# A change to a kernel

A Trainium2 kernel in raw Bass. Each change is traced through the code before it is run; then its result is given, and at the end why.

## The inputs

From the reference program:

~~~python
D_MODEL = 1024
BATCH = 1
SEQ = 256
DEPTH = 1
N_MEM = 256
MIX_WIDTH = D_MODEL
ML_HEADS = 4
ML_WIDTH = MIX_WIDTH // 2
ML_HEAD_DIM = ML_WIDTH // ML_HEADS
ML_CHUNK = 64
ML_CONV = 4
SWA_HEAD_DIM = 64
SWA_WIDTH = MIX_WIDTH - ML_WIDTH
SWA_HEADS = SWA_WIDTH // SWA_HEAD_DIM
SWA_KV_HEADS = SWA_HEADS // 4
SWA_GROUP = SWA_HEADS // SWA_KV_HEADS
SWA_KV_WIDTH = SWA_KV_HEADS * SWA_HEAD_DIM
WINDOW = 128
BLOCK = 128
REL_BUCKETS = 32
REL_MAX_DIST = 128
XA_HEADS = 4
XA_HEAD_DIM = D_MODEL // XA_HEADS
D_FF = 256 * ((8 * D_MODEL // 3 + 255) // 256)
FFN_CONV = 3
ALPHA = (2.0 * DEPTH) ** 0.25
BETA = (8.0 * DEPTH) ** -0.25
EPS = 1e-5
IN_SPLITS = (2 * ML_WIDTH, 3 * ML_WIDTH, 4 * ML_WIDTH, 4 * ML_WIDTH + ML_HEADS, 4 * ML_WIDTH + 2 * ML_HEADS, 4 * ML_WIDTH + 2 * ML_HEADS + SWA_WIDTH, 4 * ML_WIDTH + 2 * ML_HEADS + SWA_WIDTH + SWA_KV_WIDTH)
N_IN = IN_SPLITS[-1] + SWA_KV_WIDTH
f32 = jnp.float32
SC_WIDTH = D_MODEL // 4
SC_GROUPS = 4
SC_KERNEL = 3
def setup_inputs(seed=0):
    out = dict(first_inputs(seed))
    for name, value in second_inputs(seed + 1).items():
        if name != "x":
            out[name + "_2"] = value
    return out
def setup_inputs(seed=0):
    import zlib
    import numpy as np
    out = dict(_drawn_inputs(seed))
    spreads = {}
    factors = {'ml_conv_b': 8.0,
     'ml_i_bias': 42.468,
     'ml_norm_g': 4.99,
     'swa_sinks': 8.0,
     'ffn_conv_b': 5.156,
     'ssm_conv_b_2': 8.0,
     'ssm_d_2': 4.127,
     'ssm_norm_w_2': 5.217}
    for name, (base, spread) in spreads.items():
        noise = np.random.default_rng([zlib.crc32(name.encode()), seed]).standard_normal(out[name].shape)
        drawn = base * np.exp(spread * noise) if base else spread * noise
        out[name] = __import__('jax').numpy.asarray(drawn.astype(out[name].dtype))
    for name, factor in factors.items():
        out[name] = (out[name] * factor).astype(out[name].dtype)
    return out
~~~

## The kernel

This version passes the check below. Parts that the changes do not touch are left out, as marked.

~~~python
from contextlib import ExitStack
import numpy as np
import concourse.bass as bass
from concourse import mybir
F32 = mybir.dt.float32
F32R = mybir.dt.float32r
ALU = mybir.AluOpType
ACT = mybir.ActivationFunctionType
AX = mybir.AxisListType.X
T = 256
ALPHA = 2.0 ** 0.25
LN_EPS = 1e-5
RMS_EPS = 1e-6
BIG = 1e30
HALF = 4
NRAW = 6
NHL = 4
AHEAD = 3
VEC = {}
# ... lines 20 to 34 left out
class Queue:
    def __init__(self, sem):
        self.sem, self.n, self.todo, self.seen = sem, 0, [], {}
    def wait(self, *tokens):
        need = {}
        for t in tokens:
            if t is not None:
                k = id(t[0])
                if t[1] > self.seen.get(k, 0) and t[1] > need.get(k, (None, 0))[1]:
                    need[k] = t
        for k, (sem, v) in need.items():
            self.seen[k] = v
            self.todo.append(lambda e, s=sem, v=v: e.wait_ge(s, v))
    def do(self, fn, *tokens, inc=True):
        self.wait(*tokens)
        if not inc:
            self.todo.append(fn)
            return None
        self.n += 1
        self.todo.append(lambda e: fn(e).then_inc(self.sem, 1))
        return (self.sem, self.n)
    def now(self):
        return (self.sem, self.n)
class Bank:
    def __init__(self, ap):
        self.ap, self.free, self.held = ap, [], False
class Banks:
    def __init__(self, banks):
        self.banks, self.i = banks, 0
    def get(self):
        while True:
            b = self.banks[self.i % len(self.banks)]
            self.i += 1
            if not b.held:
                return b
def build(nc, A, out):
    with ExitStack() as ctx:
        def sb(name, cols, dt=F32):
            return ctx.enter_context(nc.sbuf_tensor(name, [128, cols], dt))
        def sem(name):
            return ctx.enter_context(nc.semaphore(name))
        PE, AC, DV, SP, GP = (Queue(sem(n)) for n in ("s_pe", "s_act", "s_dve", "s_sp", "s_pool"))
        con = sb("con", NC_)
        vec = sb("vec", NV)
        raw = sb("raw", NRAW * 1024)
# ... lines 80 to 89 stand in the diff
        FA = sb("FA", FA_N)
        SMALL = sb("small", 448)
        CB = sb("cb", 1024)
        bk = [Bank(ctx.enter_context(nc.psum_tensor(f"ps{i}", [128, 512], F32))[:, :]) for i in range(8)]
        lin, att = Banks(bk[0:3]), Banks(bk[3:8])
        ROWS = [SQ[:, i // 2, (i % 2) * T:(i % 2 + 1) * T] for i in range(4)] + [st[:, i, :] for i in range(3)]
        at = [0]
        def fa(blocks):
            v = FA[:, at[0] * 256:(at[0] + blocks) * 256]
            at[0] += blocks
            assert at[0] * 256 <= FA_N, at[0]
            return v
        def fat(blocks):
            return fa(blocks).rearrange("p (k t) -> p k t", t=T)
        def C(name, n=128, p=128):
            return con[0:p, CON[name]:CON[name] + n]
        def V(name, i=0, n=1, p=128):
            return vec[0:p, VEC[name] + i:VEC[name] + i + n]
        def act(o, i, f, *w, **kw):
            return AC.do(lambda e: e.activation(o, i, f, **kw), *w)
        def tt(o, a, b, op, *w):
            return DV.do(lambda e: e.tensor_tensor(o, a, b, op), *w)
        def ts(o, a, s1, s2, op0, op1, *w):
            if op1 is None:
                return DV.do(lambda e: e.tensor_scalar(o, a, s1, None, op0), *w)
            return DV.do(lambda e: e.tensor_scalar(o, a, s1, s2, op0, op1), *w)
        def stt(o, a, s, b, op0, op1, *w):
            return DV.do(lambda e: e.scalar_tensor_tensor(out=o, in0=a, scalar=s, in1=b, op0=op0, op1=op1), *w)
        def copy(o, i, *w):
            return DV.do(lambda e: e.tensor_copy(o, i), *w)
        def recip(o, i, *w):
            return DV.do(lambda e: e.reciprocal(o, i), *w)
        def rstd(o, v, eps, *w):
            t = ts(o, v, eps, None, ALU.add, None, *w)
            return t, recip(o, o, act(o, o, ACT.Sqrt, t))
        def mm(o, l, r, *w, start=True, stop=True, inc=False):
            return PE.do(lambda e: e.matmul(o, l, r, start=start, stop=stop, skip_group_check=True), *w, inc=inc)
# ... lines 127 to 129 left out
        def dma(o, i, *w, s=None, q=None):
# ... lines 131 to 134 left out
            q.wait(*w)
            q.todo.append(lambda e: e.dma_start(o, i).then_inc(s, 16))
# ... lines 137 to 139 left out
        t_x = t_xs[-1]
# ... lines 141 to 150 left out
        def add(key, w, c0, kt, mod=0, spread=False):
# ... lines 152 to 158 left out
        def add2(key, w, c0, key1, w1, c1, kt=8, mod=0):
# ... lines 160 to 163 left out
        def add_wide(key, w, c0, kt, mod=0):
            for k0 in range(0, kt, 2):
                part = (slice(0, 128), slice(0, 2), slice(0, 512),
# ... lines 167 to 175 left out
        for c in range(2):
            for k0 in (0, 4):
                parts = [(slice(0, 128), slice(0, 4), slice(128 * g, 128 * g + 128),
# ... lines 179 to 182 left out
        for k0 in (0, 4):
# ... lines 184 to 189 left out
        for c in range(4):
            plan.append(((("wout", c), 0), plain(w_out, 256 * c, 0, 4), 4, True))
            parts = [(slice(64 * g, 64 * g + 64), slice(0, 4), slice(0, 256),
# ... lines 193 to 241 left out
        hfree = [[] for _ in range(NHL)]
# ... lines 243 to 251 left out
        def load():
# ... lines 253 to 258 left out
            for ps, ks, cs, src in plan[i][1] if plan[i][3] is not None else ():
                rval[s] += 16
                dma(rawv(s, plan[i][3])[ps, ks, cs], src, *rfree[s], s=rsem[s])
# ... lines 262 to 265 left out
        t_vec = dma(vec[:, :], A["vecs"])
        t_con = dma(con[:, :], A["consts"])
# ... lines 268 to 274 left out
        def stage(later=False):
# ... lines 276 to 281 left out
            key, _, n, kind = plan[i]
# ... lines 283 to 286 left out
            src = rawv(s, kind)[:, 0:n, :]
            if kind:
                h = nhl[0] % NHL
                nhl[0] += 1
                hi, lo, fr = hlv(hir, h, kind)[:, 0:n, :], hlv(lor, h, kind)[:, 0:n, :], hfree[h]
                assert fr is not None, "its last reader is not issued yet"
                hfree[h] = None
            else:
                h = None
                hi, lo, fr = HIH[:, key[1]:key[1] + n, :], HIL[:, key[1]:key[1] + n, :], []
# ... lines 297 to 326 left out
        def weights(key, k0):
            i = take(key, k0)
            h, a, b = where[i]
            kind = plan[i][3]
            return h, hlv(hir, h, kind), hlv(lor, h, kind), a, b
        class Inp:
            def __init__(self, hi, lo):
                self.hi, self.lo, self.tok, self.free = hi, lo, {}, []
            def put(self, k, n, src, *w):
                a = act(self.hi[:, k:k + n, :], src, ACT.Copy, *w, *self.free)
                b = tt(self.lo[:, k:k + n, :], src, self.hi[:, k:k + n, :].bitcast(F32), ALU.subtract,
                       a, *w, *self.free)
                for j in range(k, k + n):
                    self.tok[j] = (a, b)
                return b
        def three(o, lh, ll, rh, rl, start, stop, low=None):
            mm(o, lh, rh, start=start, stop=False)
            a, b = (ll, rh), (lh, rl)
            mm(o, *a, start=False, stop=False)
            PE.wait(low)
            return PE.do(lambda e: e.matmul(o, *b, start=False, stop=stop, skip_group_check=True), inc=stop)
        def run(g):
            while True:
                try:
                    next(g)
                except StopIteration as e:
                    return e.value
        def linears(keys, kt, x, outs=None):
            return run(linears_g(keys, kt, x, outs))
        def linears_g(keys, kt, x, outs=None):
            bs = [lin.get() for _ in keys]
# ... lines 358 to 361 left out
            done = [None] * len(keys)
            for b in bs:
                PE.wait(*b.free)
            for k0 in range(0, kt, HALF):
                n = min(HALF, kt - k0)
                ws = [weights(key, k0) for key in keys]
                for k in range(n):
                    kk = k0 + k
                    last = kk == kt - 1
                    for c, (h, hi, lo, ta, tb) in enumerate(ws):
                        PE.wait(ta, tb, x.tok[kk][0])
                        if oo[c][0][1] == "t":
                            PE.wait(x.tok[kk][1])
                        for o, kind, *rest in oo[c]:
                            if kind == "f":
                                cv = rest[0]
                                done[c] = three(o, cv(hi, k), cv(lo, k), x.hi[:, kk, :], x.lo[:, kk, :], first[c], last,
                                                x.tok[kk][1])
                            else:
                                tk = slice(rest[0] * 128, rest[0] * 128 + 128)
                                cv = rest[1]
                                done[c] = three(o, x.hi[:, kk, tk], x.lo[:, kk, tk], cv(hi, k), cv(lo, k), first[c], last)
                            first[c] = False
                        if k == n - 1:
                            if not last:
                                fn = PE.todo.pop()
                                hfree[h] = [PE.do(fn)]
                            else:
                                hfree[h] = [done[c]]
                if k0 + HALF < kt:
                    yield
            return list(zip(bs, done))
        def wide_g(key, kt, x):
            bs = [lin.get() for _ in range(2)]
            done = [None] * 2
            for k0 in range(0, kt, 2):
                h, hi, lo, ta, tb = weights(key, k0)
                for k in range(2):
                    kk = k0 + k
                    PE.wait(ta, tb, *x.tok[kk])
                    for m in range(2):
                        if kk == 0:
                            PE.wait(*bs[m].free)
                        tk = slice(m * 128, m * 128 + 128)
                        done[m] = three(bs[m].ap, x.hi[:, kk, tk], x.lo[:, kk, tk], hi[:, k, :], lo[:, k, :], kk == 0, kk == kt - 1)
                hfree[h] = [PE.do(PE.todo.pop()) if done[1] is None else done[1]]
# ... lines 408 to 413 stand in the diff
            r = yield from linears_g([key], kt, x, outs)
            return r[0]
        def wide2(ap):
            return ap.rearrange("p (b t) -> p b t", t=T)
        xin = Inp(INH, INL)
        for t, (k, n) in zip(t_xs, ((0, 2), (2, 2), (4, 4))):
            xin.put(k, n, X[:, k:k + n, :], t)
            if k == 0:
                stage()
        def split(name, *w):
            src, hi, lo = vec[:, VEC[name]:VEC[name] + 64], HIH[:, 20, 0:64], HIL[:, 20, 0:64]
            a = act(hi, src, ACT.Copy, t_vec, *w)
            b = tt(lo, src, hi.bitcast(F32), ALU.subtract, a, *w)
            return (*(v.rearrange("p (k c) -> p k c", c=8) for v in (hi, lo)), (a, b))
        def conv2(o, ps, K, wname, bname, nb, i, *w):
            wv = lambda j, b: V(wname, j * nb + i + b)
            t = [None, None]
            for b in range(2):
                p = ps[:, b * T:(b + 1) * T]
                t[b] = act(o[:, b, :], p, ACT.Identity, *w, scale=wv(K - 1, b), bias=V(bname, i + b))
            t = [t[1], t[1]]
            for s in range(1, K):
                for b in range(2):
                    p = ps[:, b * T:(b + 1) * T]
                    t[b] = stt(o[:, b, s:T], p[:, 0:T - s], wv(K - 1 - s, b), o[:, b, s:T],
# ... lines 439 to 443 left out
        QK = fat(8)
        VM = fa(4).rearrange("p (m c) -> p m c", m=2)
        OG = fat(4)
        SQT = fat(4)
# ... lines 448 to 451 left out
        UC = SMALL[:, 0:8].rearrange("p (m h) -> p m h", m=2)
        def bias_table():
# ... lines 454 to 460 left out
            sv = nc.dram_tensor("toeplitz", [16, 8, 384], F32).ap()
            t = dma(sv.rearrange("r h n -> (r h) n"), gv, t, q=GP)
            ts_ = []
            for i in range(8):
                src = bass.AP(tensor=sv.tensor, offset=127 - 16 * i, ap=[[8 * 384 - 1, 16], [384, 8], [1, 256]])
# ... lines 466 to 471 left out
        wh, wl, tw = split("w_if")
        silu = None
        for c in range(4):
# ... lines 475 to 482 left out
            if c == 1:
                g = lin.get()
                PE.wait(*g.free, *tw)
# ... lines 486 to 507 left out
        mix = Inp(HIH[:, 8:16, :], HIL[:, 8:16, :])
# ... lines 509 to 511 left out
        def projections():
# ... lines 513 to 540 left out
            for c in range(2):
                two = yield from wide_g(("kv", 4 + c), 8, mem)
# ... lines 543 to 551 left out
        PE.wait(t9, t_con, *b.free)
        for m in range(2):
            t = tr(b.ap[:, 4 * m:4 * m + 4], U[:, m * 128:m * 128 + 128], con[0:4, 0:4], inc=(m == 1))
        PE.wait(t_fm)
# ... lines 556 to 560 left out
        b.free = [t_uc, t_em]
# ... lines 562 to 567 left out
        def mlstm(hp):
            AR, EM, DN = ml_arenas[hp]
            fr = t_bi
            h0 = 2 * hp
            bm = att.get()
            PE.wait(*bm.free, t10)
            for h in range(2):
                tm = mm(bm.ap[:, h * T:(h + 1) * T], con[0:4, h0 + h:h0 + h + 1].to_broadcast([4, 128]), Mx, inc=h == 1)
# ... lines 576 to 581 left out
            tw = None
            for h in range(2):
                act(AR[:, h, 0:256], AR[:, h, 0:256], ACT.Exp, a3, t_uc, *fr, scale=-1.0, bias=UC[:, 0, h0 + h:h0 + h + 1])
                tw = act(AR[:, h, 256:384], AR[:, h, 256:384], ACT.Exp, scale=-1.0, bias=UC[:, 1, h0 + h:h0 + h + 1])
            yield 1
            b0, b1 = att.get(), att.get()
            PE.wait(*t_qk.values(), *b0.free)
            for h in range(2):
                t = mm(b0.ap[:, h * T:(h + 1) * T], QK[:, 4 + h0 + h, 0:128], QK[:, h0 + h, :], inc=h == 1)
            PE.wait(*b1.free)
            for h in range(2):
                tb = mm(b1.ap[:, h * 128:(h + 1) * 128], QK[:, 4 + h0 + h, 128:256], QK[:, h0 + h, 128:256], inc=h == 1)
# ... lines 594 to 600 left out
            PE.wait(tS, t_v, *bd.free)
# ... lines 602 to 608 left out
            PE.wait(*bn.free)
            for h in range(2):
                cs = slice((h0 + h) * 128, (h0 + h + 1) * 128)
# ... lines 612 to 629 left out
            tq = act(DN, EM, ACT.Square, tc, td)
            yield 1
            bv = att.get()
            PE.wait(tq, *bv.free)
# ... lines 634 to 647 left out
        def swa(gg, at0, fr, bo):
            at[0] = at0
            LG = fa(6).rearrange("p (j n) -> p j n", j=4)
# ... lines 651 to 655 left out
            PE.wait(*b0.free, got["sq"], got["skv"])
# ... lines 657 to 661 left out
            for jj in range(2):
                b1 = att.get()
                PE.wait(*b1.free)
# ... lines 665 to 670 left out
            ta = DV.do(lambda e: e.tensor_reduce(mx[:, 0, :], LG[:, :, 0:128], AX, ALU.max), tl)
            ta = DV.do(lambda e: e.tensor_reduce(mx[:, 1, :], LG[:, :, 128:384], AX, ALU.max))
# ... lines 673 to 693 left out
            for x in range(3):
                bt = att.get()
                PE.wait(*bt.free, tpr)
                for j in range(4):
                    t = tr(bt.ap[:, j * 128:(j + 1) * 128], LG[:, j, x * 128:(x + 1) * 128], C("ident"), inc=j == 3)
                tpt = act(PT[:, x, :, :], bt.ap.rearrange("p (j q) -> p j q", j=4), ACT.Copy, t, *fr)
                bt.free = [tpt]
            yield 1
            PE.wait(tpt, *bo[0].free, *bo[1].free)
            mm(bo[0].ap[P, :], SVT[:, 0, P], PT[:, 0, :, :])
            mm(bo[1].ap[P, :], SVT[:, 0, P], PT[:, 1, :, :], start=True, stop=False)
            to = mm(bo[1].ap[P, :], SVT[:, 1, P], PT[:, 2, :, :], start=False, stop=True, inc=True)
            got["att", gg] = to
        def swa_end(bo):
            for n in range(2):
                tq = copy(SQT[:, :, n * 128:(n + 1) * 128], bo[n].ap.rearrange("p (j q) -> p j q", j=4), got["att", 0], got["att", 1])
                bo[n].free, bo[n].held = [tq], False
            mix.put(4, 4, SQT, tq)
        def rotate(gens, filler):
            gens = list(gens)
            while gens:
                for g in list(gens):
                    n = next(g, None)
                    if n is None:
                        gens.remove(g)
                    for _ in range(n or 0):
                        next(filler, None)
        fill = projections()
        rotate([mlstm(0), mlstm(1)], fill)
        fr = [PE.now(), DV.now(), AC.now()]
        bo = [att.get(), att.get()]
        for b in bo:
            b.held = True
        rotate([swa(0, tmp0, fr, bo), swa(1, base, fr, bo)], fill)
# ... lines 728 to 736 stand in the diff
        stb = {}
        sumf = [[]]
        XS_SUM = st[:, 0:2, :]
        DG = st[:, 2:4, :].rearrange("p a (m n) -> p a m n", m=2)
        SN = SMALL[:, 424:436]
        o1024 = con[:, CON["o1024"]:CON["o1024"] + 1]
        def preload(fn):
            act(SN[0:1, 11:12], con[0:1, CON["ones"]:CON["ones"] + 1], fn, t_con)
        def part(a, q, i, *w):
            b, n = stb["b"].ap, stb["n"]
            for which, v in ((0, a), (1, q)):
                if v is None:
                    continue
                PE.wait(w[which])
                for m in range(2):
                    col = (2 * which + m) * n + i
                    t = mm(b[:, col:col + 1], v[:, m * 128:(m + 1) * 128], o1024, inc=m == 1)
            return t
# ... lines 755 to 761 stand in the diff
                stb["q"], stb["m"] = q, t
                return q
            if c < 3:
                stb["q"] = tt(SQ[:, 0, :], SQ[:, 0, :], SQ[:, 1, :], ALU.add, q, stb["q"])
                sqf[1] = [stb["q"]]
                if mean:
                    prev = X[:, 0:2, :] if c == 1 else XS_SUM
                    stb["m"] = tt(XS_SUM, prev, src, ALU.add, t, stb["m"], *sumf[0])
                if c == 2:
                    tq = tt(SQ[:, 0, 0:T], SQ[:, 0, 0:T], SQ[:, 0, T:2 * T], ALU.add, stb["q"])
                    tm = tt(st[:, 0, :], st[:, 0, :], st[:, 1, :], ALU.add, stb["m"]) if mean else None
                    def early():
                        open_stats(2)
                        sqf[0] = sumf[0] = [part(st[:, 0, :] if mean else None, SQ[:, 0, 0:T], 0, tm, tq)]
# ... lines 776 to 796 stand in the diff
            if plan[staged[0]:] and plan[staged[0]][3] is True and hfree[nhl[0] % NHL] is not None:
                low = stage(later=True)
            b, n = stb["b"], stb["n"]
            bm = None
            lo = 0 if mean else 2
            a = DV.do(lambda e: e.tensor_reduce(SN[:, lo:4], b.ap[:, lo * n:4 * n].rearrange("p (c i) -> p c i", i=n), AX,
                                                ALU.add), t)
            b.free = [a]
            if mean:
                a = tt(SN[:, 8:10], SN[:, 0:2], SN[:, 0:2], ALU.mult, a)
                a = stt(SN[:, 2:4], SN[:, 2:4], eps, SN[:, 8:10], ALU.add, ALU.subtract, a)
                a = ts(SN[:, 2:4], SN[:, 2:4], eps, None, ALU.max, None, a)
            else:
                a = ts(SN[:, 2:4], SN[:, 2:4], eps, None, ALU.add, None, a)
            q = act(SN[:, 4:6], SN[:, 2:4], ACT.Sqrt, a)
            if mean:
                bm = spread(SN[:, 0:2], 0)
            recip(SN[:, 6:8], SN[:, 4:6], q)
            br = spread(SN[:, 6:8], 1)
            if low:
                low()
            return bm, br
# ... lines 819 to 825 stand in the diff
                k, n = u
                d = dst(k, n)
                for i in range(n):
                    if inp is not None:
                        x = ts(d[:, i, :], d[:, i, :], gcol(k + i), bcol(k + i), ALU.mult, ALU.add, a, t_vec, h)
                    else:
                        x = act(d[:, i, :], d[:, i, :], ACT.Identity, a, t_vec, scale=gcol(k + i), bias=bcol(k + i))
                if inp is None:
                    fin.update({k + i: x for i in range(n)})
                    return x
                x = tt(inp.lo[:, k:k + n, :], d, inp.hi[:, k:k + n, :].bitcast(F32), ALU.subtract, x, h, *inp.free)
                for i in range(n):
                    inp.tok[k + i] = (h, x)
                if dfree is not None:
                    dfree[k // 2 % 2] = [x]
                return x
            for k, n in UNITS:
                d = dst(k, n)
                a = src(k, n)
                fr = dfree[k // 2 % 2] if dfree is not None else []
                if bm is not None:
                    t = tt(d, a, over(bm[0].ap[:, 0:T], n), ALU.subtract, bm[1], *w, *fr)
                    bm[0].free = [t]
                    t = tt(d, d, over(br.ap[:, 0:T], n), ALU.mult, tr_, t)
                else:
                    t = tt(d, a, over(br.ap[:, 0:T], n), ALU.mult, tr_, *w, *(ready[k + i] for i in range(n)), *fr)
                br.free = [t]
                if inp is not None:
                    for i in range(n):
                        h = act(inp.hi[:, k + i, :], d[:, i, :], ACT.Identity, t, t_vec, *inp.free,
                                scale=gcol(k + i), bias=bcol(k + i))
                else:
                    h = square(k, n, d, t)
                if inp is None:
                    held.append(((k, n), t, h))
                    continue
# ... lines 862 to 867 stand in the diff
            for p in held[:3]:
                tail(*p)
            sqp["rest"] = [lambda p=p: tail(*p) for p in held[3:]]
            return fin
        def layer_norm(gn, bn, inp, t, square=None):
# ... lines 873 to 885 stand in the diff
        PY = fa(4).rearrange("p (s m q) -> p s m q", s=2, m=2)
# ... lines 887 to 897 stand in the diff
        def xattn():
            lg = {}
            pr = {}
            pf = [[], []]
            yf = [[], []]
            for i in range(6):
                if i < 4:
                    h = i
                    b = att.get()
                    PE.wait(*b.free, tqc[h], *t_kc)
                    for n in range(2):
                        for d in range(2):
                            t = mm(b.ap[:, n * T:(n + 1) * T], QC[:, 2 * h + d, n * 128:(n + 1) * 128], KC[:, 2 * h + d, :],
                                   start=d == 0, stop=d == 1, inc=(n == 1 and d == 1))
                    mxx, nmx, rsx = (SX[:, 32 * h + 2 * k:32 * h + 2 * k + 2] for k in range(3))
                    t = DV.do(lambda e, b=b, mxx=mxx: e.tensor_reduce(mxx, wide2(b.ap), AX, ALU.max), t, *ph)
                    t = ts(nmx, mxx, -0.0625, None, ALU.mult, None, t)
                    for n in range(2):
                        te = act(PX[:, h % 2, n, :], b.ap[:, n * T:(n + 1) * T], ACT.Exp, t, *pf[h % 2], *ph, scale=0.0625,
                                 bias=nmx[:, n:n + 1], accum_out=rsx[:, n:n + 1])
                    b.free = [te]
                    t = recip(rsx, rsx, te)
                    for n in range(2):
                        t2_ = ts(PX[:, h % 2, n, :], PX[:, h % 2, n, :], rsx[:, n:n + 1], None, ALU.mult, None, t)
                    lg[h] = t2_
                if 1 <= i < 5:
                    h = i - 1
                    b = att.get()
                    PE.wait(*b.free, lg[h])
                    for m in range(2):
                        for n in range(2):
                            t = tr(b.ap[:, m * T + n * 128:m * T + n * 128 + 128], PX[:, h % 2, n, m * 128:m * 128 + 128],
                                   C("ident"), inc=(m == 1 and n == 1))
                    pf[h % 2] = [t]
                    pr[h] = act(PY[:, h % 2, :, :], wide2(b.ap), ACT.Copy, t, *yf[h % 2])
                    b.free = [pr[h]]
                if i >= 2:
                    h = i - 2
                    b = att.get()
                    PE.wait(*b.free, pr[h])
                    for d in range(2):
                        for m in range(2):
                            t = mm(b.ap[:, d * T:(d + 1) * T], VC[:, m, h * 256 + d * 128:h * 256 + d * 128 + 128],
                                   PY[:, h % 2, m, :], start=m == 0, stop=m == 1, inc=(d == 1 and m == 1))
                    yf[h % 2] = [t]
                    t = copy(OCF[:, 2 * h:2 * h + 2, :], wide2(b.ap), t, *ph)
# ... lines 944 to 966 stand in the diff
        def hid_put(c, t):
# ... lines 968 to 982 stand in the diff
            b, t = linear(("down", c), 22, hid)
            t = resid(c, b, t)
            t = stats(c, X[:, 2 * c:2 * c + 2, :], t, True)
        def fold():
            if sqp["fold"]:
                p, h = sqp["fold"]
                if p == 0:
                    open_stats(4)
                v = SQ[:, p % 2, 0:T]
                t = tt(v, v, SQ[:, p % 2, T:2 * T], ALU.add, h)
                sqp["t"] = part(None, v, p, None, t)
                sqf[p % 2] = [sqp["t"]]
                sqp["fold"] = None
        sqp = {"fold": None}
        def square3(k, n, d, t):
            b = k // 2 % 2
            s_ = SQ[:, b, (k % 2) * T:(k % 2 + n) * T].rearrange("p (b t) -> p b t", t=T)
            for i in range(n):
                h = act(s_[:, i, :], d[:, i, :], ACT.Square, t, *sqf[b], scale=V("ln3_g", k + i), bias=V("ln3_b", k + i))
            if k % 2 or n == 2:
                fold()
                sqp["fold"] = k // 2, h
            return h
        t_x3 = layer_norm("ln3_g", "ln3_b", None, t, square3)
        at[0] = 0
        ph = [PE.now(), DV.now(), AC.now()]
        def mod_bias(a, b):
            return tt(MOD[:, a:b], MOD[:, a:b], V("mod_b", a, b - a), ALU.add, DV.now())
        t_gm = stt(GM[:, 0:8], MOD[:, 8:16], 1.0, V("g_pre_mix", n=8), ALU.add, ALU.mult, mod_bias(0, 16))
        HB = fat(4)
        hb_free = [[], []]
        def pre_norm(gi, si, inp, t):
            _, br = finish(False, RMS_EPS, t)
            for fn in sqp.pop("rest", ()):
# ... lines 1017 to 1020 left out
        h1.free = [PE.now()]
        pre_norm(0, 0, h1, sqp["t"])
        at[0] = base2 = 0
        Z = fat(4)
# ... lines 1025 to 1031 left out
        def ev(name, dst, func=None, got=None):
# ... lines 1033 to 1039 left out
        wh, wl, tw = split("w_dt", PE.now())
        two = linears([("q", 2), ("k", 2)], 8, h1)
# ... lines 1042 to 1044 left out
        PE.wait(*bdt.free, *tw)
# ... lines 1046 to 1050 left out
        b.free = [t_v2]
        dt, aa, ee, uu, ac, nac, one = (v[0:8, :] for v in ROWS)
        def dt_chain():
# ... lines 1054 to 1057 left out
            ta = ts(uu, ee, 1.0, None, ALU.add, None, t)
            yield
            tl = act(aa, uu, ACT.Ln, ta)
            tb = stt(ee, uu, -1.0, ee, ALU.add, ALU.subtract, ta)
# ... lines 1062 to 1075 left out
            PE.wait(*b.free, t_nac, t_dt)
# ... lines 1077 to 1087 left out
        for i, (n, dst) in enumerate((("xs0", XS[:, 0:2, :]), ("xs1", XS[:, 2:4, :]), ("bc", BCT))):
# ... lines 1089 to 1101 left out
        b.free = [t]
# ... lines 1103 to 1105 left out
        b.free = [t]
# ... lines 1107 to 1116 left out
        b.free = [t]
# ... lines 1118 to 1122 left out
        GLS = fat(16)
        t_gl = {}
        t_br = {}
        def gates():
            def gate(c):
                b, t = yield from linear_g(("gl", c), 8, h1)
                dst = GLS[:, 2 * c:2 * c + 2, :] if c < 8 else GLC[:, 2 * c - 16:2 * c - 14, :]
# ... lines 1130 to 1132 left out
            def branch(key, c, x, g):
                b, t = yield from linear_g((key, c), 2, x)
                dst = GLS[:, 2 * g:2 * g + 2, :]
# ... lines 1136 to 1150 left out
        ZT = fa(3).rearrange("p (h n) -> p h n", h=2)
        LK = fa(3).rearrange("p (h n) -> p h n", h=2)
        LM = fa(3).rearrange("p (h n) -> p h n", h=2)
        GLC = fat(8)
        def sbreak():
            fr = []
            ms = C("mstrict").unsqueeze(1).to_broadcast([128, 2, 128])
            for hp in range(2):
                b0 = [att.get(), att.get()]
                for h in range(2):
                    P = slice(64 * h, 64 * h + 64)
                    PE.wait(*b0[h].free, t_q2, t_k2)
# ... lines 1163 to 1166 left out
                ta = act(LK, ZT, ACT.Abs, tz, *fr)
# ... lines 1168 to 1176 left out
                br, bs = att.get(), att.get()
                r3 = wide2(br.ap)
                PE.wait(*br.free, tlm)
# ... lines 1180 to 1192 left out
                PE.wait(*bo.free, t, t_v2)
                for h in range(2):
                    P = slice(64 * h, 64 * h + 64)
                    cs = slice(hp * 128 + 64 * h, hp * 128 + 64 * h + 64)
# ... lines 1197 to 1201 left out
                fr = [t]
# ... lines 1203 to 1206 left out
        def ssm_values():
            for m in range(2):
                b = att.get()
                PE.wait(*b.free, *t_xs)
# ... lines 1211 to 1217 left out
        def ssm_scores(gi, *w):
            P = slice(64 * gi, 64 * gi + 64)
            b = att.get()
            PE.wait(*b.free)
# ... lines 1222 to 1225 left out
        def ssm_pair(gi, hp, AR, n, *w):
            h0 = 4 * gi + 2 * hp
            b = att.get()
            PE.wait(*b.free, t_ac)
# ... lines 1230 to 1242 left out
            PE.wait(*bo.free, t, got["xd"])
            for h in range(2):
                P2_ = slice(64 * h, 64 * h + 64)
                cs = slice((h0 + h) * 64, (h0 + h) * 64 + 64)
# ... lines 1247 to 1254 left out
        def ssm_norm(gi):
            y2 = XS[:, 2 * gi:2 * gi + 2, :]
            tq = act(Z[:, 2 * gi:2 * gi + 2, :], y2, ACT.Square, got["pair", gi, 0][0], got["pair", gi, 1][0])
            yield 2
            b = att.get()
            PE.wait(*b.free, tq)
# ... lines 1261 to 1280 left out
        for _ in fill:
# ... lines 1282 to 1284 left out
        for c in range(4):
            SGC = GLC[:, 2 * c:2 * c + 2, :]
# ... lines 1287 to 1292 left out
            done = (2 * c, 2, SGC, t)
# ... lines 1294 to 1297 left out
        def post(key, kt, inp, gi, waits, last):
            two = linears([(key, 0), (key, 1)], kt, inp) if kt == 8 else []
            for c in range(4):
                b, t = two[c] if c < len(two) else linear((key, c), kt, inp)
                ts_ = stats(c, wide2(b.ap), t, False)
                for i in range(2):
                    k = 2 * c + i
                    tm_ = act(MO[:, k, :], b.ap[:, i * T:(i + 1) * T], ACT.Copy, t, t_gm, *waits, scale=GM[:, gi + k:gi + k + 1])
# ... lines 1306 to 1308 left out
            for c in range(4):
# ... lines 1310 to 1312 left out
                xc = X[:, 2 * c:2 * c + 2, :]
# ... lines 1314 to 1328 left out
        h2.free = [PE.now()]
# ... lines 1330 to 1336 left out
        gfree = [[DV.now(), AC.now()] for _ in range(NG)]
        hd = Inp(HIH, HIL)
        hd.free = [PE.now()]
        two = linears([("fi", 0), ("fi", 11)], 8, h2)
# ... lines 1341 to 1354 left out
        SP.wait(*o)
# ... lines 1356 to 1358 left out
        def _(e):
# ... lines 1360 to 1362 left out
        def _(e):
# ... lines 1364 to 1366 left out
        def _(e):
# ... lines 1368 to 1370 left out
        def _(e):
# ... lines 1372 to 1374 left out
        def _(e):
# ... lines 1376 to 1443 left out
~~~

## The check

Each version is built for the chip and then run in the instruction-level simulator with its race detector on. The run must end, and the outputs must be finite and agree with the reference within bounds. A version can fail by a data race, a semaphore race, a deadlock, NaN or inf, wrong values, a read of memory that it has not written, or a refusal by the build. The simulator fills memory that was never written with NaN and refuses most reads of bytes that still belong to an earlier tile.

## Change 1, to the kernel above

~~~diff
--- before.py
+++ after.py
@@ -80,10 +80,13 @@
         hir = sb("hir", NHL * 1024, F32R)
         lor = sb("lor", NHL * 1024, F32R)
         X = sb("X", 2048)[:, :].rearrange("p (k t) -> p k t", t=T)
-        INH = sb("INH", 2048, F32R)[:, :].rearrange("p (k t) -> p k t", t=T)
-        INL = sb("INL", 2048, F32R)[:, :].rearrange("p (k t) -> p k t", t=T)
-        HIH = sb("HIH", 22 * T, F32R)[:, :].rearrange("p (k t) -> p k t", t=T)
-        HIL = sb("HIL", 22 * T, F32R)[:, :].rearrange("p (k t) -> p k t", t=T)
+        TE = T + 4
+        INHX = sb("INH", 8 * TE, F32R)[:, :].rearrange("p (k t) -> p k t", t=TE)
+        INLX = sb("INL", 8 * TE, F32R)[:, :].rearrange("p (k t) -> p k t", t=TE)
+        INH, INL = INHX[:, :, 0:T], INLX[:, :, 0:T]
+        HIHF, HILF = sb("HIH", 22 * T, F32R), sb("HIL", 22 * T, F32R)
+        HIH = HIHF[:, :].rearrange("p (k t) -> p k t", t=T)
+        HIL = HILF[:, :].rearrange("p (k t) -> p k t", t=T)
         SQ = sb("SQ", 1024)[:, :].rearrange("p (a n) -> p a n", a=2)
         st = sb("st", 4 * T)[:, :].rearrange("p (a t) -> p a t", t=T)
         FA_N = 60 * 256
@@ -408,6 +411,40 @@
                 if k0 + 2 < kt:
                     yield
             return list(zip(bs, done))
+        class Late(Inp):
+            def __init__(self, hi, lo, n):
+                super().__init__(hi, lo)
+                self.n, self.ext = n, []
+            def put_scaled(self, k, src, g, *w):
+                a = act(self.hi[:, k, 0:T], src, ACT.Copy, *w, *self.free, scale=g)
+                self.tok[k] = (a, stt(self.lo[:, k, 0:T], src, g, self.hi[:, k, 0:T].bitcast(F32), ALU.mult, ALU.subtract,
+                                      a, *w, *self.free))
+            def vector(self, i, src, *w):
+                h = self.hi[:, :, T + i:T + i + src.shape[2]]
+                a = act(h, src, ACT.Copy, *w, *self.free)
+                b = tt(self.lo[:, :, T + i:T + i + src.shape[2]], src, h.bitcast(F32), ALU.subtract, a, *w, *self.free)
+                self.ext = [a, b]
+        def late_g(keys, x):
+            bs = [(lin.get(), att.get()) for _ in keys]
+            done = [None] * len(keys)
+            PE.wait(*x.ext)
+            for k0 in (0, HALF):
+                ws = [weights(key, k0) for key in keys]
+                for k in range(HALF):
+                    kk = k0 + k
+                    for c, (h, hi, lo, ta, tb) in enumerate(ws):
+                        PE.wait(ta, tb, x.tok[kk][0])
+                        for j, b in enumerate(bs[c]):
+                            if kk == 0:
+                                PE.wait(*b.free)
+                            cs = slice(128 * j, 128 * j + 128)
+                            done[c] = three(b.ap[:, 0:T + x.n], hi[:, k, cs], lo[:, k, cs], x.hi[:, kk, 0:T + x.n],
+                                            x.lo[:, kk, 0:T + x.n], kk == 0, kk == 7, x.tok[kk][1])
+                        if k == HALF - 1:
+                            hfree[h] = [done[c] if kk == 7 else PE.do(PE.todo.pop())]
+                    if kk < 7:
+                        yield
+            return list(zip(bs, done))
         def linear(key, kt, x, outs=None):
             return linears([key], kt, x, outs)[0]
         def linear_g(key, kt, x, outs=None):
@@ -728,9 +765,9 @@
         swa_end(bo)
         for _ in fill:
             pass
-        def resid(c, b, t, alpha=ALPHA):
+        def resid(c, b, t, *w):
             xc = X[:, 2 * c:2 * c + 2, :]
-            t = stt(xc, xc, alpha, wide2(b.ap), ALU.mult, ALU.add, t, t_x)
+            t = stt(xc, xc, ALPHA, wide2(b.ap), ALU.mult, ALU.add, t, *w)
             b.free = [t]
             return t
         sqf = [[], []]
@@ -755,7 +792,7 @@
         def open_stats(n):
             stb["b"], stb["n"] = att.get(), n
             PE.wait(t_con, *stb["b"].free)
-        def stats(c, src, t, mean):
+        def stats(c, src, t, mean, defer=False):
             sq = SQ[:, int(c > 0), :].rearrange("p (b t) -> p b t", t=T)
             q = act(sq, src, ACT.Square, t, *sqf[int(c > 0)])
             if c == 0:
@@ -776,21 +813,76 @@
                     stb["early"] = early
                     preload(ACT.Sqrt)
                 return tq if c == 2 else stb["q"]
-            stb["early"]()
             tm = tt(st[:, 1, :], src[:, 0, :], src[:, 1, :], ALU.add, t) if mean else None
             tq = tt(SQ[:, 1, 0:T], SQ[:, 1, 0:T], SQ[:, 1, T:2 * T], ALU.add, q)
-            t = part(st[:, 1, :] if mean else None, SQ[:, 1, 0:T], 1, tm, tq)
-            sqf[1] = [t]
-            sumf[0] = [t]
-            return t
-        def spread(v, i):
-            dg = DG[:, i, :, :]
-            t = tt(dg, C("ident").unsqueeze(1).to_broadcast([128, 2, 128]), v.unsqueeze(2).to_broadcast([128, 2, 128]),
-                   ALU.mult, DV.now(), t_con, *dgf[i])
-            b = att.get()
-            t = mm(b.ap[:, 0:T], C("ones"), dg.rearrange("p m n -> p (m n)"), t, *b.free, inc=True)
+            def parts():
+                stb["early"]()
+                t = part(st[:, 1, :] if mean else None, SQ[:, 1, 0:T], 1, tm, tq)
+                sqf[1] = [t]
+                sumf[0] = [t]
+                return t
+            return parts if defer else parts()
+        def diag(v, i):
+            return tt(DG[:, i, :, :], C("ident").unsqueeze(1).to_broadcast([128, 2, 128]),
+                      v.unsqueeze(2).to_broadcast([128, 2, 128]), ALU.mult, DV.now(), t_con, *dgf[i])
+        def spread(v, i, t=None, b=None):
+            t = t or diag(v, i)
+            b = b or att.get()
+            t = mm(b.ap[:, 0:T], C("ones"), DG[:, i, :, :].rearrange("p m n -> p (m n)"), t, *b.free, inc=True)
             dgf[i] = [t]
             return b, t
+        def moments(t):
+            b, n = stb["b"], stb["n"]
+            a = DV.do(lambda e: e.tensor_reduce(SN[:, 0:4], b.ap[:, 0:4 * n].rearrange("p (c i) -> p c i", i=n), AX, ALU.add), t)
+            b.free = [a]
+            a = tt(SN[:, 8:10], SN[:, 0:2], SN[:, 0:2], ALU.mult, a)
+            a = stt(SN[:, 2:4], SN[:, 2:4], LN_EPS, SN[:, 8:10], ALU.add, ALU.subtract, a)
+            a = ts(SN[:, 2:4], SN[:, 2:4], LN_EPS, None, ALU.max, None, a)
+            q = act(SN[:, 4:6], SN[:, 2:4], ACT.Sqrt, a)
+            tm = diag(SN[:, 0:2], 0)
+            recip(SN[:, 6:8], SN[:, 4:6], q)
+            return tm, diag(SN[:, 6:8], 1)
+        MB, RB = st[:, 0, :], st[:, 1, :]
+        def rows_out(ts_):
+            b = att.get()
+            fr = b.free
+            PE.wait(*fr)
+            rows = []
+            for i, row in enumerate((MB, RB)):
+                o = b.ap[:, i * T:(i + 1) * T]
+                t = mm(o, C("ones"), DG[:, i, :, :].rearrange("p m n -> p (m n)"), ts_[i], inc=True)
+                dgf[i] = [t]
+                rows.append(t)
+            rows = [act(row, b.ap[:, i * T:(i + 1) * T], ACT.Copy, rows[i]) for i, row in enumerate((MB, RB))]
+            b.free = [rows[1]]
+            return tuple((Bank(row), t) for row, t in zip((MB, RB), rows))
+        def late_ln(g, parts, early=None):
+            n, t, tok, rows = 0, None, None, None
+            while True:
+                try:
+                    next(g)
+                except StopIteration as e:
+                    return e.value, rows
+                n += 1
+                if n == 2:
+                    tok = moments(parts())
+                if n == 5:
+                    rows = rows_out(tok)
+                    if early:
+                        early(rows)
+        def centre(i, unit, n, dst, ts_, *w):
+            bs, t = unit
+            vs = [SMALL[:, 328 + 6 * i + 3 * j:331 + 6 * i + 3 * j] for j in range(2)]
+            for j, b in enumerate(bs):
+                a = copy(vs[j][:, 0:n], b.ap[:, T:T + n], t)
+                a = stt(dst[:, j, :], MB, vs[j][:, 0:1], b.ap[:, 0:T], ALU.mult, ALU.subtract, a, *ts_, *w)
+                b.free = [a]
+            return vs, tt(dst, dst, over(RB, 2), ALU.mult, a)
+        def normal(i, unit, dst, ts_, *w):
+            vs, a = centre(i, unit, 2, dst, ts_, *w)
+            for j in range(2):
+                t = act(dst[:, j, :], dst[:, j, :], ACT.Identity, a, scale=-1.0, bias=vs[j][:, 1:2])
+            return t
         dgf = [[], []]
         def finish(mean, eps, t):
             low = None
@@ -819,7 +911,9 @@
         UNITS = ((0, 1), (1, 1), (2, 2), (4, 2), (6, 2))
         def over(ap, n):
             return ap.unsqueeze(1).to_broadcast([128, n, T])
-        def apply(bm, br, src, dst, gcol, bcol, inp, *w, dfree=None, square=None, ready=None):
+        def apply(*a, **kw):
+            return run(apply_g(*a, **kw))
+        def apply_g(bm, br, src, dst, gcol, bcol, inp, *w, dfree=None, square=None, ready=None):
             br, tr_ = br
             pend, held, fin = None, [], {}
             def tail(u, a, h):
@@ -862,6 +956,7 @@
                 if pend:
                     tail(*pend)
                 pend = ((k, n), t, h)
+                yield
             if inp is not None:
                 return tail(*pend)
             fold()
@@ -873,13 +968,21 @@
             bm, br = finish(True, LN_EPS, t)
             xs = lambda k, n: X[:, k:k + n, :]
             return apply(bm, br, xs, xs, lambda k: V(gn, k), lambda k: V(bn, k), inp, square=square)
-        for c in range(4):
-            b, t = linear(("wout", c), 8, mix)
-            t = resid(c, b, t)
-            t = stats(c, X[:, 2 * c:2 * c + 2, :], t, True)
-        x1 = Inp(INH, INL)
-        x1.free = [PE.now()]
-        layer_norm("ln1_g", "ln1_b", x1, t)
+        def vec3(name):
+            return V(name, n=8).unsqueeze(2)
+        def norm_in(key, kt, inp, xg, gcol, tw, *w):
+            for c in range(4):
+                b, t = linear((key, c), kt, inp)
+                t = resid(c, b, t, *w[c])
+                parts = stats(c, X[:, 2 * c:2 * c + 2, :], t, True, defer=True)
+                for k in (2 * c, 2 * c + 1):
+                    xg.put_scaled(k, X[:, k, :], gcol(k), t, tw)
+            return parts
+        xg = Late(INHX, INLX, 2)
+        xg.free = [PE.now()]
+        xg.vector(0, vec3("ln1_g"), t_vec)
+        xg.vector(1, vec3("ln1_b"), t_vec)
+        parts = norm_in("wout", 8, mix, xg, lambda k: V("ln1_g", k), t_vec, *[[t_x]] * 4)
         at[0] = base
         QC = fat(8)
         PX = fa(4).rearrange("p (s n m) -> p s n m", s=2, n=2)
@@ -887,11 +990,21 @@
         SX = SMALL[:, 40:168]
         ph = [PE.now(), DV.now(), AC.now()]
         tqc = []
-        two = linears([("xq", 0), ("xq", 1)], 8, x1)
+        two, rows = late_ln(late_g([("xq", 0), ("xq", 1)], xg), parts)
+        t_rows = [rows[0][1], rows[1][1]]
+        t_x1 = []
+        def x_update():
+            c = len(t_x1)
+            xc = X[:, 2 * c:2 * c + 2, :]
+            t = tt(xc, xc, over(MB, 2), ALU.subtract, *t_rows)
+            t = tt(xc, xc, over(RB, 2), ALU.mult, t)
+            t_x1.append([act(X[:, k, :], X[:, k, :], ACT.Identity, t, scale=V("ln1_g", k), bias=V("ln1_b", k))
+                         for k in (2 * c, 2 * c + 1)])
         for c in range(4):
-            b, t = two[c] if c < 2 else linear(("xq", c), 8, x1)
-            tqc.append(copy(QC[:, 2 * c:2 * c + 2, :], wide2(b.ap), t, *ph))
-            b.free = [tqc[-1]]
+            u = two[c] if c < 2 else run(late_g([("xq", c)], xg))[0]
+            tqc.append(normal(c, u, QC[:, 2 * c:2 * c + 2, :], t_rows, *ph))
+            if c in (1, 2):
+                x_update()
         oc = Inp(INH, INL)
         oc.free = [PE.now()]
         OCF = fat(8)
@@ -944,23 +1057,37 @@
                     b.free = [t]
                     oc.put(2 * h, 2, OCF[:, 2 * h:2 * h + 2, :], t)
                 yield
-        for _ in xattn():
-            pass
-        for c in range(4):
-            b, t = linear(("xo", c), 8, oc)
-            t = resid(c, b, t)
-            t = stats(c, X[:, 2 * c:2 * c + 2, :], t, True)
+        xg = Late(*(v[:, 0:8 * (T + 2)].rearrange("p (k t) -> p k t", t=T + 2) for v in (HIHF, HILF)), 2)
+        xg.free = [PE.now()]
+        for i, _ in enumerate(xattn()):
+            if i in (3, 4):
+                x_update()
+        xg.vector(0, vec3("ln2_g"))
+        xg.vector(1, vec3("ln2_b"))
+        parts = norm_in("xo", 8, oc, xg, lambda k: V("ln2_g", k), t_vec, *t_x1)
         x2 = Inp(INH, INL)
         x2.free = [PE.now()]
-        layer_norm("ln2_g", "ln2_b", x2, t)
         at[0] = base
         NG = 3
         GA = [fat(2) for _ in range(NG)]
         GB = [fat(2) for _ in range(NG)]
         gfree = [[PE.now(), DV.now(), AC.now()] for _ in range(NG)]
         hid = Inp(HIH, HIL)
+        xs = lambda k, n: X[:, k:k + n, :]
+        ln2 = []
+        def ln2_start(rows):
+            ln2.append(apply_g(*rows, xs, xs, lambda k: V("ln2_g", k), lambda k: V("ln2_b", k), x2))
+            for _ in range(3):
+                next(ln2[0])
+        two, rows = late_ln(late_g([("up", 0), ("up", 11)], xg), parts, ln2_start)
         hid.free = [PE.now()]
-        two = linears([("up", 0), ("up", 11)], 8, x2)
+        t_rows = [rows[0][1], rows[1][1]]
+        t_up = []
+        for u, dst in zip(two, (GA[1], GB[1])):
+            t_up.append(normal(len(t_up), u, dst, t_rows, *gfree[1]))
+            next(ln2[0], None)
+        for _ in ln2[0]:
+            pass
         late = None
         def hid_mul(c, tgl, tc):
             return c, tt(GA[c % NG], GA[c % NG], GB[c % NG], ALU.mult, tgl, *tc)
@@ -968,15 +1095,17 @@
             gfree[c % NG] = [hid.put(2 * c, 2, GA[c % NG], t)]
         for c in range(11):
             s = c % NG
-            b, t = linear(("up", c), 8, x2) if c else two[0]
+            b, t = linear(("up", c), 8, x2) if c else (Bank(GA[1].rearrange("p b t -> p (b t)")), t_up[0])
             m = hid_mul(*late) if late else None
             tc = conv2(GA[s], b.ap, 3, "ffn_conv_w", "ffn_conv_b", 44, 2 * c, t, *gfree[s])
             b.free = tc
             if m:
                 hid_put(*m)
-            b, t = linear(("up", 11 + c), 8, x2) if c else two[1]
+            b, t = linear(("up", 11 + c), 8, x2) if c else (Bank(GB[1].rearrange("p b t -> p (b t)")), t_up[1])
             tc2 = conv2(GB[s], b.ap, 3, "ffn_conv_w", "ffn_conv_b", 44, 22 + 2 * c, t, *gfree[s])
             b.free = tc2
+            if c == 0:
+                gfree[1] = [*tc, *tc2]
             late = (c, act(GA[s], GA[s], ACT.Gelu_apprx_tanh, *tc), tc2)
         hid_put(*hid_mul(*late))
         for c in range(4):
~~~

### Trace

**Step 1. The hunks in order.**
- Buffers: INH and INL become 8 x 260 with a 256-column view. HIH and HIL also get flat handles.
- `Late` and `late_g`: operands with two extra columns. Each output block takes its own bank, one from `lin` and one from `att`, 258 columns wide.
- `resid`: waits are now passed in; `t_x` is dropped.
- `stats`: `parts` is closed over and may be deferred.
- `diag`, `spread`, `moments`, `rows_out`, `late_ln`, `centre`, `normal`: these use st rows 0 to 3, SN, SMALL 328 to 351 and `att` banks.
- `apply` becomes the generator `apply_g`.
- wout/ln1/xq and xo/ln2/up are rewired. `x_update` is added, and the first up pair lands in GA[1] and GB[1].

**Step 2. Layout.** The two buffers grow by 8 x 4 x 4 = 128 bytes each per partition, which is small. The second Late takes `v[:, 0:8 * (T + 2)]`, 2064 of 5632 columns. Columns 2048 to 2063 overlap mix slot 8. `xg.free = [PE.now()]` comes after the wout linears, whose last matmuls increment, so the overlap is covered. `split` uses slot 20, which starts at column 5120 and is untouched.

**Step 3. Late's writes before reads.** `put_scaled` fills columns 0:256 of slot k, and `vector(0)` and `vector(1)` fill columns 256 and 257. The matmul reads 0:258. `PE.wait(*x.ext)` holds only the last vector's tokens, but those come later on the same two counters, so the earlier vector is included. The first matmul waits `x.tok[kk][0]`, and the one that reads lo waits `x.tok[kk][1]` through `low`. 258 fp32 columns is 1032 bytes, inside a 2 KiB bank.

**Step 4. late_g by hand.** At kk=0 each of the four banks is waited and started. At kk=3, `hfree[h] = ... PE.do(PE.todo.pop())` pops the last todo, which is the raw closing matmul of `three` (stop False, so no increment). No yield lies between the two. At kk=7 `done[c]` is the j=1 token, and PE completes matmuls in order, so j=0 is covered. There are seven yields, so n reaches 7 and both n==2 and n==5 occur.

**Step 5. att ring.** The xq pair takes two `att` banks, `open_stats` inside `parts` a third, and `rows_out` a fourth. The fifth goes to ("xq",2), and ("xq",3) wraps to the first, which `centre` has already freed. No bank is handed out with a stale `free`.

**Step 6. Deferred stats.** With defer, `early` runs at n==2. st[:,0,:] and SQ[:,0,0:T] must keep their c==2 values until then. For c==3, `tm` writes st[:,1,:] and `tq` writes SQ[:,1,0:T], so neither is disturbed. The `early` closure belongs to the c==2 call and keeps its own `tm` and `tq`. This closes.

**Step 7. moments.** `diag(SN[:, 0:2], 0)` waits `DV.now()`, `recip` waits the Sqrt token, and the second `diag` again waits `DV.now()`, which is the recip. The returned tokens are two DVE values: the first is before the recip and the second after it.

**Step 8. rows_out.** Question: do two engines meet in its bank? One bank `b` is taken for both rows. The loop issues matmul 0 into columns 0:256 with an increment, giving `rows[0]`, and matmul 1 into columns 256:512, giving `rows[1]`. Matmul 1 waits `ts_[1]`. The copies follow: `rows = [act(row, b.ap[:, i * T:(i + 1) * T], ACT.Copy, rows[i]) ...]`.

The first copy waits only `rows[0]`. It may therefore start on ScalarE as soon as matmul 0 is complete, while matmul 1 is still writing the same bank on the same 128 partitions. Could an earlier ACT wait cover `rows[1]`? `Queue.wait` drops a wait only if `seen` already has the value, and `rows[1]` was created just above in the same function, so nothing on ACT can have waited it. Does the reverse order hold? Matmul 1 waits only a DVE token and `b.free`, not the first copy. Nothing orders the pair.

The Trainium skill's PSUM page says that a TensorE write against a ScalarE read in one bank and quadrant collides even at disjoint columns, and that guarding must be by bank, not address. Matmul 1 follows matmul 0 directly on PE, so the overlap is not remote. The removed `spread` took a separate `att.get()` bank for each row. Other printed lines wait the last token of a bank: `inc=j == 3` in swa and `t = [t[1], t[1]]` in conv2.

**Step 9. MB and RB.** Their ACT writes follow PE tokens later than `part`'s reads of the same st rows. Every later reader (`centre`, `x_update`, `apply_g`) is on DVE behind `t_rows`, and the next writer of XS_SUM, the DVE `tt` in `stats` at c == 1, waits `t`, `resid`'s DVE token, which is later than those reads. This part is ordered.

**Step 10. Algebra.** The product is W'(gx) with extra columns W'g and W'b. `centre` forms m·W'g − W'(gx), multiplies by RB, and `normal` scales by −1 and adds W'b. That is the normalised product, so the sign is right.

**Step 11. X updates.** `x_update` runs at c=1 and 2 and at i=3 and 4, giving four entries for `*t_x1`. Its DVE writes follow `t_rows`, ACT tokens later than the Square and `put_scaled` reads of X. `resid` waits `w[c]`. For down, X was last written by DVE, and the down result depends on those chains through x2 and hid.

**Step 12. Up pair.** GA[1] and GB[1] are written under `gfree[1]` and read by conv2 into slot 0; `gfree[1] = [*tc, *tc2]` then protects them. `hid.free` is set after the pair's matmuls. Who else uses SMALL 328 to 351 is in left-out lines.

**Step 13. Weighing.** Waits name tokens already issued, so no cycle appears, and the values are algebraically right. The defect met first is the `rows_out` pair in step 8: an ACT read of a bank which PE may be writing, ordered by nothing. It is first reached in the xq pair. The forecast is a PSUM bank conflict reported as a race.

Verdict before the run: it fails with a data race (chance of passing: 10 in 100).

### Result

The version failed with a data race.

~~~text
PsumBankConflict: PSUM bank conflict (core 0): Activation READ(ps6) and the earlier PE WRITE(ps6) both use PSUM bank 6, partitions 0-31, and nothing orders them: the earlier instruction is PE instruction #1199 and engine Activation is only synchronized with PE instructions through #1198.
Prior Instruction I-2276 :  PE Matmult wait:S[s_dve]>=222 out=[dt.float32@ps6_set+256:[[512, 128], [1, 256]]] in=[dt.float32@st_set+768:[[1024, 128], [1, 256]], dt.float32@con_set+512:[[897, 128], [1, 128]]] start_tensor_calc=True stop_tensor_calc=True tile_size=(128, 128) tile_position=(0, 0)  update:S[s_pe]++1
Current Instruction I-8256 : ACT Activation wait:S[s_pe]>=111 out=[dt.float32@st_set:[[1024, 128], [1, 256]]] in=[dt.float32@ps6_set:[[512, 128], [1, 256]], 0, 1, 0] func=ActivationFunctionType.Copy  update:S[s_act]++1
~~~

## Trying a fix

Step 8 found this fault: PE #1199, I-2276, writes `ps6` from column 256, while I-8256, the first `rows_out` copy, waits only for s_pe 111 and knows PE through #1198. That copy must also wait for `rows[1]`, keeping the single bank.

~~~diff
--- before.py
+++ after.py
@@ -854,5 +854,5 @@
                 dgf[i] = [t]
                 rows.append(t)
-            rows = [act(row, b.ap[:, i * T:(i + 1) * T], ACT.Copy, rows[i]) for i, row in enumerate((MB, RB))]
+            rows = [act(row, b.ap[:, i * T:(i + 1) * T], ACT.Copy, rows[1]) for i, row in enumerate((MB, RB))]
             b.free = [rows[1]]
             return tuple((Bank(row), t) for row, t in zip((MB, RB), rows))
~~~

`rows[1]` is the later PE token, so both ScalarE copies start after both writes to the bank. PE never waits for either copy before issuing the second matmul, so no cycle arises, and no bank or space is added. The `late_g` banks are already read behind their pair's last token. What remains is a fault hidden behind this one, perhaps in the left-out users of SMALL 328 to 351 or the second norm. Chance of passing: 80 in 100.

The patched version passed the check.

The pass confirms the cause: with both copies behind `rows[1]`, no conflict was reported, on this bank or in the second norm; the patched version was not run on a chip. The patch cures the fault. It gives up only the overlap of the first copy with the second matmul, which was the fault itself. The forecast's remark about SMALL 328 to 351 guessed at left-out lines; no fault showed there.

## Why change 1 failed

The Trainium skill's PSUM page decides it: guard by bank and quadrant, not by address. Before the change, `spread` took its own `att.get()` bank for each row.

A chip is exposed to harm: the page measured TensorE writing against ScalarE reading one bank and quadrant, disjoint columns included, as `PSUM_COLLISION` with mostly wrong reads.

The trace in hindsight. Step 8 decided it, with the right pair, bank sharing and missing wait.

Step 9 holds: the two copies in `rows_out` are the ACT writes it names, the printed readers after them are on DVE, and the next writer of XS_SUM is the DVE `tt` in `stats` at c == 1.

Both examples in step 8's "Other printed lines wait the last token of a bank" fit: swa's `inc=j == 3` is the last PE token of its bank, and conv2's `t = [t[1], t[1]]` makes the DVE reads of either half of `ps` wait for the last ACT read of it.

The patched version leaves the printed algebra, the Late layout and the deferred statistics unchanged, and the simulator reported no fault in them. SMALL columns 328 to 351 rested on left-out lines; no fault was reported there.

To carry over. When several matmuls write one PSUM bank in the same quadrant, check that every ScalarE or VectorE access to that bank and quadrant is ordered against each of them, whatever columns it touches: either the access waits for the matmul, or the matmul waits for the access.
